# Edge scatter-add: two-pass one-hot sort, adjacency matmuls, guarded general path

A Trainium2 kernel in Tile, and a series of changes to it. Each change is traced through the code, then its result is given.

The kernel adds `node_features[src]` into row `dst` of the output for 65536 edges. `_fast` routes edges with one-hot matmuls in two passes: six parts q place them by destination block, then eight groups g place them by source block. Each of 32 slots builds 128×128 edge-count blocks on TensorE and multiplies them with `xr`, which holds the features as two float32r parts. VectorE makes keys and one-hots, GpSimd makes payloads and part of the running counts, and ScalarE evacuates PSUM; Tile's semaphores and tag slots order them under `tc.manual_schedule()`. `flag` detects bucket overflow, and `_general` then recomputes everything with indirect DMAs.

## The reference

~~~python
import numpy as np
def setup_inputs():
    num_nodes, num_edges, dim = 4096, 65536, 128
    src = np.random.randint(0, num_nodes, size=num_edges)
    dst = np.random.randint(0, num_nodes, size=num_edges)
    return {
        "node_features": np.random.randn(num_nodes, dim).astype(np.float32),
        "edge_index_src": src.astype(np.int32),
        "edge_index_dst": dst.astype(np.int32),
    }
def reference(node_features: np.ndarray, edge_index_src: np.ndarray,
              edge_index_dst: np.ndarray) -> np.ndarray:
    num_nodes, dim = node_features.shape
    output = np.zeros((num_nodes, dim), dtype=np.float32)
    for i in range(len(edge_index_src)):
        output[edge_index_dst[i]] += node_features[edge_index_src[i]]
    return output
import numpy as _np_drawn
_drawn = setup_inputs
def setup_inputs():
    _np_drawn.random.seed(219964988)
    return _drawn()
~~~

## The kernel

This version passes the check below.

~~~python
from contextlib import ExitStack
import concourse.bass as bass
import concourse.tile as tile
from concourse import bass_utils, mybir
from concourse._compat import with_exitstack
from concourse.masks import make_identity, make_lower_triangular
P = 128
F32 = mybir.dt.float32
F32R = mybir.dt.float32r
BF16 = mybir.dt.bfloat16
I32 = mybir.dt.int32
U16 = mybir.dt.uint16
OP = mybir.AluOpType
AX = mybir.AxisListType
NB = 32
NCH = 24
NJ = 22
NH = NCH // 2
NQ = NCH // 4
QH = NQ // 2
CODE0 = 0x2000
BIG = 4096.0
GROUPS = (4,) * 8
WARM = 38
LATER = (1, 3)
WHOLE = (1, 2)
STEPS = {1: (1, 1), 3: (2,), 4: (2,), 5: (2,)}
for _g in range(3, 8):
    for _s in (4 * _g - 10, 4 * _g - 9, 4 * _g - 8, 4 * _g - 4, 4 * _g - 3):
        STEPS[_s] = STEPS.get(_s, ()) + (_g,)
WIN = ((0, 7, 0, 64), (7, 14, 4, 100), (14, NJ, 20, P))
@with_exitstack
def kernel_body(
    ctx: ExitStack,
    tc: tile.TileContext,
    node_features: bass.AP,
    edge_index_src: bass.AP,
    edge_index_dst: bass.AP,
    out: bass.AP,
):
    nc = tc.nc
    N, D = node_features.shape
    E = edge_index_src.shape[0]
    T = E // P
    src32 = edge_index_src.tensor.reshape([E]).bitcast(I32)
    dst32 = edge_index_dst.tensor.reshape([E]).bitcast(I32)
    cst = ctx.enter_context(tc.tile_pool(name="cst", bufs=1))
    flagp = ctx.enter_context(tc.tile_pool(name="flagp", bufs=1))
    fmax = flagp.tile([P, 16], F32, name="fmax")
    flag_i = flagp.tile([1, 1], I32, name="flag_i")
    ident = cst.tile([P, P], F32, name="ident")
    make_identity(nc, ident[:])
    with ExitStack() as fast:
        fast.enter_context(tc.manual_schedule())
        _fast(fast, tc, node_features, src32, dst32, out, ident, fmax, flag_i, T)
    over = nc.values_load(flag_i[0:1, 0:1], min_val=0, max_val=1)
    with tc.If(over > 0):
        _general(tc, node_features, edge_index_src, edge_index_dst, out, ident)
def _fast(ctx, tc, X, src32, dst32, out, ident, fmax, flag_i, T):
    nc = tc.nc
    V, S, G, PE = nc.vector, nc.scalar, nc.gpsimd, nc.tensor
    COPY = mybir.ActivationFunctionType.Copy
    RELU = mybir.ActivationFunctionType.Relu
    sb1 = ctx.enter_context(tc.tile_pool(name="sb1", bufs=1))
    sb2 = ctx.enter_context(tc.tile_pool(name="sb2", bufs=2))
    ps = ctx.enter_context(tc.tile_pool(name="ps", bufs=2, space=bass.MemoryType.PSUM))
    NT = NCH * NJ
    raw = sb1.tile([P, 5 * NT], I32, name="raw", tag="c1")
    rawd = raw[:, :2 * NT].rearrange("p (t w) -> p t w", w=2)
    raws = raw[:, 2 * NT:4 * NT].rearrange("p (t w) -> p t w", w=2)
    code_i = raw[:, 4 * NT:].bitcast(U16)[:, :NT]
    sblk_i = raw[:, 4 * NT:].bitcast(U16)[:, NT:]
    QN = [(T // 4 + NQ - 1 - q) // NQ for q in range(NQ)]
    runs = [(0, 1), (1, 2), (2, NQ)]
    assert QN[0] <= NJ and sum(QN) * 4 == T
    assert all(QN[q] == QN[a] for a, b in runs for q in range(a, b))
    for a, b in runs:
        at, n = 8 * sum(QN[:a]), 4 * QN[a]
        for queue, of, to in ((nc.sync, dst32, rawd), (nc.scalar, src32, raws)):
            queue.dma_start(
                out=to.rearrange("p (q n) w -> p q n w", q=NQ)[:, a:b, :n],
                in_=bass.AP(of, at, [[2 * T, P], [2 * n, b - a], [2, n], [1, 2]]))
    for t, v in ((rawd, 4096), (raws, 0)):
        for a, b in runs:
            if QN[a] < NJ:
                V.memset(t.rearrange("p (q n) w -> p q n w", q=NQ)[:, a:b, 4 * QN[a]:], v)
    NX = 4
    BX = NB // NX
    xft = sb1.tile([P, NX, BX, P], F32, name="xf", tag="F")
    xf = [xft[:, i] for i in range(NX)]
    def load_x():
        V.memset(xft[:, :, 0, :1], 0.0)
        for i in range(NX):
            nc.sync.dma_start(out=xf[i], in_=X[i * BX * P:(i + 1) * BX * P, :].rearrange(
                "(s p) f -> p s f", p=P))
    identb = sb1.tile([P, P], BF16, name="identb")
    before = sb1.tile([P, P], BF16, name="before")
    ones = sb1.tile([P, P], BF16, name="ones")
    early2 = sb1.tile([P, 2 * P], BF16, name="early2")
    early = early2[:, :P]
    lists = sb1.tile([P, 4], BF16, name="lists")
    dests = sb1.tile([P, 4], BF16, name="dests")
    minus = sb1.tile([P, 1], F32, name="minus")
    one = sb1.tile([P, 1], F32, name="one")
    iota = sb1.tile([P, P], U16, name="iota")
    iotas = sb1.tile([P, P], U16, name="iotas")
    G.memset(ones[:], 1.0)
    p1 = [sb1.tile([P, 2, NJ, P], BF16, name=f"p1{i}", tag=f"t2{i}") for i in range(2)]
    for t in p1:
        for j0, j1, m0, m1 in WIN:
            if m0 > 0:
                V.memset(t[:, :, j0:j1, :m0], 0.0)
            if m1 < P:
                V.memset(t[:, :, j0:j1, m1:], 0.0)
    V.tensor_copy(out=identb[:], in_=ident[:])
    def keep_busy(n):
        psw = ps.tile([P, 512], F32, name="psw", tag="psA", bufs=4)
        for i in range(n):
            PE.matmul(out=psw[:, :P], lhsT=ones[:], rhs=ones[:], start=True, stop=True)
    keep_busy(WARM)
    loaded = sb1.tile([P, 1], F32, name="loaded")
    S.activation(out=loaded[:], in_=ones[:, :1], func=RELU)
    G.affine_select(out=before[:], in_=ones[:], pattern=[[1, P]], base=0,
                    channel_multiplier=-1, compare_op=OP.is_gt, fill=0.0)
    G.affine_select(out=early[:], in_=before[:], pattern=[[1, P]], base=0,
                    channel_multiplier=-1, compare_op=OP.not_equal, fill=BIG)
    G.memset(early2[:, P:], 1.0)
    G.memset(minus[:], -BIG)
    G.memset(one[:], 1.0)
    G.iota(iota[:], pattern=[[1, P]], base=0, channel_multiplier=0)
    G.iota(iotas[:], pattern=[[1, P]], base=CODE0 >> 7, channel_multiplier=0)
    iota4 = sb1.tile([P, NB, 4], U16, name="iota4")
    G.iota(iota4[:], pattern=[[1, NB], [0, 4]], base=1, channel_multiplier=0)
    iotax = sb1.tile([P, NB // 2, 2], U16, name="iotax")
    G.iota(iotax[:], pattern=[[2, NB // 2], [-1, 2]], base=1, channel_multiplier=0)
    psi = ps.tile([P, 4, P // 2], I32, name="psi", tag="psi", bufs=1)
    V.tensor_copy(out=psi[:, 0], in_=iota[:].bitcast(I32))
    def selectors():
        with nc.allow_low_precision(reason="zeros and ones"):
            for t, by in ((lists, "p (k b) -> p k b"), (dests, "p (b k) -> p k b")):
                V.tensor_reduce(out=t[:], in_=identb[:].rearrange(by, k=4), op=OP.add, axis=AX.X)
    def more_iotas(which):
        for i, t in which:
            V.tensor_copy(out=psi[:, i, :t.shape[1] // 2], in_=t.bitcast(I32))
    piota, piotas = psi[:, 0].bitcast(U16), psi[:, 1].bitcast(U16)
    pswap = psi[:, 3].bitcast(U16)
    p2a = sb1.tile([P, 2, NCH, P], BF16, name="p2a")
    NL = NJ * 4
    d_lo = raw[:, :2 * NT].bitcast(U16).rearrange("p (t w) -> p t w", w=4)[:, :, 0]
    s_lo = raw[:, 2 * NT:4 * NT].bitcast(U16).rearrange("p (t w) -> p t w", w=4)[:, :, 0]
    kd = sb1.tile([P, NQ, NL, 2], U16, name="kd", tag="K0")
    kab = sb1.tile([P, NQ, NL], F32, name="kab", tag="K1")
    def by_quad(t):
        return t.rearrange("p (q j l) -> p q j l", q=NQ, l=4)
    def dst_keys(q):
        V.tensor_single_scalar(
            out=kd[:, q].rearrange("p (j l) k -> p j l k", l=4),
            in_=by_quad(d_lo)[:, q, :, :, None].to_broadcast([P, NJ, 4, 2]),
            scalar=7, op=OP.logical_shift_right)
    def codes():
        V.tensor_scalar(out=code_i, in0=s_lo, scalar1=127, scalar2=7,
                        op0=OP.bitwise_and, op1=OP.logical_shift_left)
        V.scalar_tensor_tensor(out=code_i, in0=d_lo, scalar=127, in1=code_i,
                               op0=OP.bitwise_and, op1=OP.bitwise_or)
        V.tensor_single_scalar(out=sblk_i, in_=s_lo, scalar=7, op=OP.logical_shift_right)
    def words(a, b):
        ts = slice(a * NL, b * NL)
        to = kab[:].rearrange("p q n -> p (q n)")
        for dt, k, v, bias in ((U16, 1, code_i, CODE0), (BF16, 0, sblk_i, 1)):
            S.activation(out=to.bitcast(dt).rearrange("p (n k) -> p n k", k=2)[:, ts, k],
                         in_=v[:, ts], func=COPY, bias=float(bias))
    xr = [sb1.tile([P, NB // 2, 2, P], F32R, name=f"xr{h}") for h in range(2)]
    def x_part(i, v, hs=(0, 1)):
        blks = slice(i % 2 * BX, (i % 2 + 1) * BX)
        if v == 0:
            S.copy(out=xr[i // 2][:, blks, 0, :], in_=xf[i])
        else:
            for h in hs:
                bs = slice(i % 2 * BX + h * BX // 2, i % 2 * BX + (h + 1) * BX // 2)
                G.tensor_tensor(out=xr[i // 2][:, bs, 1, :], op=OP.subtract,
                                in0=xf[i][:, h * BX // 2:(h + 1) * BX // 2],
                                in1=xr[i // 2][:, bs, 0, :])
    oh1, sums, rank1, v1 = {}, {}, {}, {}
    def onehot(dst, keys2, n, m=P, io=None, m0=0):
        io = (piota if io is None else io)[:, None, m0:m0 + m].to_broadcast([P, n, m])
        V.tensor_tensor(
            out=dst.rearrange("p i (m k) -> p i m k", k=2),
            in0=io.rearrange("p i (m k) -> p i m k", k=2),
            in1=keys2[:, :, None, :].to_broadcast([P, n, m // 2, 2]), op=OP.is_equal)
    def oh1q(q):
        return oh1[q // 2][:, q % 2]
    def buckets1(q):
        if q % 2 == 0:
            oh1[q // 2] = sb1.tile([P, 2, NL, NB], BF16, name="oh1", tag=f"o{q // 2}")
        onehot(oh1q(q), kd[:, q], NL, NB, io=pswap if q % 2 else piota)
    def column_sums1(q):
        pst = ps.tile([P, 512], F32, name="pst", tag=("ps2", "pso")[q % 2], bufs=1)
        for j in range(NJ):
            PE.matmul(out=pst[:, j:j + 1],
                      lhsT=oh1q(q)[:, 4 * j:4 * j + 4, :].rearrange("p l b -> p (l b)"),
                      rhs=ones[:, :1], start=True, stop=True)
        sums[q] = pst
    def scan(q):
        pst = sums[q]
        if q == 0:
            sums[q] = sb1.tile([P, NJ], BF16, name="sums1")
        else:
            sums[q] = sb2.tile([P, NJ], F32, name="sums")
        V.tensor_tensor_scan(out=sums[q][:], data0=ones[:, :NJ], data1=pst[:, :NJ],
                             initial=-BIG if q else 0.0, op0=OP.mult, op1=OP.add)
    def before_by_two(oh, cum, biases):
        psc = ps.tile([P, 512], F32, name="psc", tag="psA", bufs=4)
        for i in range(len(biases)):
            at = 2 * i * P
            PE.matmul(out=psc[:, at:at + 2 * P], lhsT=oh[:, 2 * i], rhs=early2[:],
                      start=True, stop=False)
            PE.matmul(out=psc[:, at + P:at + 2 * P], lhsT=oh[:, 2 * i + 1], rhs=early2[:, :P],
                      start=False, stop=True)
        for i, bias in enumerate(biases):
            S.activation(out=cum[:, 2 * i:2 * i + 2].rearrange("p j e -> p (j e)"),
                         in_=psc[:, 2 * i * P:2 * (i + 1) * P], func=RELU, bias=bias)
    def counts_by_two(q):
        cum = sb1.tile([P, NJ, P], BF16, name="cum", tag=f"c{q % 2}")
        col = oh1q(q).rearrange("p (j l) b -> p j (l b)", l=4)
        for j0 in range(0, NJ, 4):
            js = range(j0, min(j0 + 4, NJ))
            before_by_two(col[:, j0:js.stop], cum[:, j0:js.stop],
                          [sums[q][:, j - 1:j] if j else minus[:] for j in js[::2]])
            yield
        psr = ps.tile([P, 512], F32, name="psr", tag="psA", bufs=4)
        for j in range(NJ):
            PE.matmul(out=psr[:, 4 * j:4 * j + 4], lhsT=cum[:, j], rhs=lists[:],
                      start=True, stop=True)
        take_ranks(q, psr)
    def take_ranks(q, psr):
        rank1[q] = sb2.tile([P, 4, NJ, 2], BF16, name="rank1", bufs=3)
        for k in range(2):
            S.copy(out=rank1[q][:, :, :, k], in_=psr[:, :NL].rearrange("p (j l) -> p l j", l=4))
    def counts(q):
        cum = sb1.tile([P, NB, NL], BF16, name="cum", tag=f"c{q % 2}")
        for j0 in range(0, NJ, 4):
            n = min(4, NJ - j0)
            psc = ps.tile([P, 512], F32, name="psc", tag="psA", bufs=4)
            PE.matmul(out=psc[:, :n * P], lhsT=early[:],
                      rhs=oh1q(q)[:, 4 * j0:4 * (j0 + n), :].rearrange("p t b -> p (t b)"),
                      start=True, stop=j0 + n == 1)
            for j in range(max(j0, 1), j0 + n):
                PE.matmul(out=psc[:, (j - j0) * P:(j - j0 + 1) * P],
                          lhsT=sums[q][:, j - 1:j].to_broadcast([P, P]), rhs=identb[:],
                          start=False, stop=j == j0 + n - 1)
            S.activation(out=cum[:, :, 4 * j0:4 * (j0 + n)], func=RELU, bias=minus[:],
                         in_=psc[:, :n * P].rearrange("p (t b) -> p b t", b=NB))
            yield
        psr = ps.tile([P, 512], F32, name="psr", tag="psA", bufs=4)
        for b in range(NB):
            PE.matmul(out=psr[:, :NL], lhsT=identb[:], rhs=cum[:, b, :],
                      start=b == 0, stop=b == NB - 1)
        take_ranks(q, psr)
    def count(q, n=99):
        for _ in range(n):
            next(counting[q], None)
    counting = [counts_by_two(q) if q else counts(q) for q in range(NQ)]
    def spread1(q):
        v1[q] = sb1.tile([P, NL, NB], F32, name="v1", tag=f"A{q % 2}")
        for l in range(4):
            G.tensor_tensor(out=v1[q][:, l::4], in0=oh1q(q)[:, l::4], op=OP.mult,
                            in1=kab[:, q, l::4, None].to_broadcast([P, NJ, NB]))
    def place(q):
        at = (q % 2 * QH + q // 2) * 4
        return slice(at, at + 4)
    sa = sb1.tile([P, NCH, NB], BF16, name="sa")
    sbk = sb1.tile([P, NCH, NB], BF16, name="sbk")
    def move1(q, meanwhile):
        tag, bufs = ("psA", 4) if q == NQ - 2 else ("misc", 1)
        psm = ps.tile([P, 512], F32, name="psm", tag=tag, bufs=bufs)
        for l in range(4):
            t = p1[l // 2]
            n = QN[q]
            for j0, j1, m0, m1 in WIN:
                j1 = min(j1, n)
                onehot(t[:, l % 2, j0:j1, m0:m1], rank1[q][:, l, j0:j1], j1 - j0, m1 - m0, m0=m0)
            meanwhile(l)
            for j in range(n):
                PE.matmul(out=psm[:, l * 64:(l + 1) * 64], lhsT=t[:, l % 2, j, :],
                          rhs=v1[q][:, 4 * j + l].bitcast(BF16),
                          start=j == 0, stop=j == n - 1)
        pv = psm[:, :256].rearrange("p (l b k) -> p l b k", l=4, k=2)
        S.copy(out=sbk[:, place(q), :], in_=pv[:, :, :, 0])
        S.copy(out=sa[:, place(q), :], in_=pv[:, :, :, 1])
    done = []
    def evacuate(k, pso):
        res = sb2.tile([P, 512], F32, name="res")
        S.copy(out=res[:], in_=pso[:])
        done.append((k, res))
    def finish():
        for k, res in done:
            psx = ps.tile([P, 512], F32, name="psx", tag="misc", bufs=1)
            for i in range(4):
                PE.transpose(psx[:, i * P:(i + 1) * P], res[:, i * P:(i + 1) * P], ident[:])
            rows = sb2.tile([P, 4, P], F32, name="rows", bufs=1)
            S.copy(out=rows[:].rearrange("p i f -> p (i f)"), in_=psx[:])
            nc.sync.dma_start(
                out=out[4 * k * P:4 * (k + 1) * P, :].rearrange("(i p) f -> p i f", p=P),
                in_=rows[:])
        done.clear()
    def leave(k, pso):
        res = sb2.tile([P, 512], F32, name="res")
        rows = sb2.tile([P, 4, P], F32, name="rows", bufs=1)
        parts = [(0, S.copy, nc.sync, "misc"), (1, V.tensor_copy, nc.scalar, "ps2")]
        for h, copy, _, _ in parts:
            copy(out=res[:, h * 256:(h + 1) * 256], in_=pso[:, h * 256:(h + 1) * 256])
        for h, copy, queue, tag in parts:
            psx = ps.tile([P, 512], F32, name="psx", tag=tag, bufs=1)
            for i in range(2):
                at = (2 * h + i) * P
                PE.transpose(psx[:, i * P:(i + 1) * P], res[:, at:at + P], ident[:])
            copy(out=rows[:, 2 * h:2 * h + 2].rearrange("p i f -> p (i f)"), in_=psx[:, :256])
            queue.dma_start(
                out=out[(4 * k + 2 * h) * P:(4 * k + 2 * h + 2) * P, :].rearrange(
                    "(i p) f -> p i f", p=P), in_=rows[:, 2 * h:2 * h + 2])
    dst_keys(0)
    buckets1(0)
    load_x()
    column_sums1(0)
    keep_busy(6)
    more_iotas([(1, iotas[:]), (2, iota4[:].rearrange("p s k -> p (s k)"))])
    scan(0)
    selectors()
    more_iotas([(3, iotax[:].rearrange("p s k -> p (s k)"))])
    for q in range(1, NQ):
        dst_keys(q)
    codes()
    buckets1(1)
    count(0, 4)
    words(0, 1)
    spread1(0)
    count(0, 2)
    words(1, NQ)
    keep_busy(16)
    column_sums1(1)
    spread1(1)
    buckets1(2)
    count(0)
    scan(1)
    column_sums1(2)
    buckets1(3)
    count(1, 6)
    scan(2)
    column_sums1(3)
    keys2 = {}
    p2b = [p2a[:, 0], p2a[:, 1]]
    rank2 = sb1.tile([P, len(GROUPS), 2, NCH, 2, 2], BF16, name="rank2")
    T0 = {}
    def start0():
        T0["o"] = sb1.tile([P, NCH, NB, 4], BF16, name="oh0", tag="oh0")
        both = sb1.tile([P, 2, NCH, NB, 4], BF16, name="vc0", tag="o0")
        T0["v"], T0["c"] = both[:, 0], both[:, 1]
        T0["s"] = sb1.tile([P, NCH], F32, name="sums0")
        T0["r"] = rank2[:, 0]
        T0["p"] = ps.tile([P, 512], F32, name="pst0", tag="pso", bufs=1)
        T0["x"] = ps.tile([P, 512], F32, name="ps0", tag="ps2", bufs=1)
    def keys0(q):
        cs = place(q)
        V.tensor_tensor(
            out=T0["o"][:, cs], op=OP.is_equal,
            in0=psi[:, 2].bitcast(U16).rearrange("p (s k) -> p s k", k=4)[
                :, None].to_broadcast([P, 4, NB, 4]),
            in1=sbk[:, cs, None, :4].to_broadcast([P, 4, NB, 4]))
    def payloads0(q):
        cs = place(q)
        G.tensor_tensor(
            out=T0["v"][:, cs], in0=T0["o"][:, cs], op=OP.mult,
            in1=sa[:, cs, None, :4].to_broadcast([P, 4, NB, 4]))
    def sums0(q):
        cs = place(q)
        for c in range(cs.start, cs.stop):
            PE.matmul(out=T0["p"][:, c:c + 1], rhs=ones[:, :1], start=True, stop=True,
                      lhsT=T0["o"][:, c].rearrange("p s k -> p (s k)"))
    def scan0(q):
        cs = slice(place(q).start // NH * NH, place(q).stop)
        V.tensor_tensor_scan(out=T0["s"][:, cs], data0=ones[:, :cs.stop - cs.start], initial=-BIG,
                             data1=T0["p"][:, cs], op0=OP.mult, op1=OP.add)
    def counts0(q):
        cs = place(q)
        before_by_two(T0["o"][:, cs].rearrange("p c s k -> p c (s k)"),
                      T0["c"][:, cs].rearrange("p c s k -> p c (s k)"),
                      [T0["s"][:, c - 1:c] if c % NH else minus[:]
                       for c in range(cs.start, cs.stop, 2)])
    def ranks0(cs, psr, halves=1):
        n = cs.stop - cs.start
        psr = psr[:, :halves * 4 * n]
        to = T0["r"].rearrange("p j (h c) u k -> p h c j u k", h=2)
        h0 = cs.start // NH
        at = slice(cs.start % NH, cs.start % NH + n)
        for h in range(halves):
            for c in range(n):
                PE.matmul(out=psr[:, 4 * (n * h + c):4 * (n * h + c) + 4], rhs=dests[:],
                          lhsT=T0["c"][:, (h0 + h) * NH + at.start + c].rearrange("p s k -> p (s k)"),
                          start=True, stop=True)
        for h in range(halves):
            for k in range(2):
                S.copy(out=to[:, h0 + h, at, :, :, k],
                       in_=psr[:, 4 * n * h:4 * n * (h + 1)].rearrange(
                           "p (c j u) -> p c j u", j=2, u=2))
    def ranks0_apart(cs):
        ranks0(cs, ps.tile([P, 512], F32, name="psr0", tag="psA", bufs=4))
    def pair_onehot(t, r, cs):
        onehot(t[:, cs].rearrange("p c (u m) -> p (c u) m", u=2),
               r[:, cs].rearrange("p c u k -> p (c u) k"), 2 * (cs.stop - cs.start), 64)
    def permute0(j, cs):
        pair_onehot(p2b[j], T0["r"][:, j], cs)
    def permuted0(j, spans):
        for c in [c for span in spans for c in range(span.start, span.stop)]:
            at = (c // NH * 2 + j) * 64
            PE.matmul(out=T0["x"][:, at:at + 64], lhsT=p2b[j][:, c, :],
                      rhs=T0["v"][:, c, :, 2 * j:2 * j + 2], start="x0" not in T0,
                      stop=c == last0.stop - 1, skip_group_check=True)
            T0["x0"] = True
    def take_pairs(pa, x):
        x = x.rearrange("p (a j s u) -> p a j s u", a=2, j=2, u=2)
        d = pa.rearrange("p (s j a) -> p a j s", j=2, a=2)
        S.copy(out=d[:64], in_=x[:64, :, :, :, 0])
        for a in range(2):
            S.copy(out=d[64:, 1 - a], in_=x[64:, a, :, :, 1])
    def put_keys(k, pa):
        ks = [sb2.tile([P, 4 * NB, 2], U16, name=n) for n in ("slo2", "dlo2")]
        pau = pa.bitcast(U16).rearrange("p (n w) -> p n w", w=2)[:, :, 1:].to_broadcast([P, 4 * NB, 2])
        for t, arg, op in zip(ks, (7, 127), (OP.logical_shift_right, OP.bitwise_and)):
            V.tensor_single_scalar(out=t[:], in_=pau, scalar=arg, op=op)
        keys2[k] = ks
    last0 = place(NQ - 1)
    EARLY0 = (slice(0, 8), slice(NH, NH + 8))
    def beside(q, l):
        if (q, l) == (2, 2):
            start0()
            keys0(0)
            keys0(1)
        if (q, l) == (2, 3):
            sums0(0)
            sums0(1)
        if (q, l) == (3, 0):
            scan0(0)
            scan0(1)
            counts0(0)
            counts0(1)
        if (q, l) in ((3, 2), (4, 2), (5, 2)):
            keys0(q - 1)
        if (q, l) in ((3, 3), (4, 3), (5, 3)):
            sums0(q - 1)
        if (q, l) in ((4, 0), (5, 0)):
            scan0(q - 2)
            counts0(q - 2)
        if (q, l) == (5, 0):
            for p in range(4):
                payloads0(p)
        if (q, l) == (5, 1):
            x_part(2, 0)
        if (q, l) == (5, 2):
            ranks0(EARLY0[0], T0["x"][:, 384:], 2)
            x_part(0, 1, (0,))
            payloads0(4)
        if (q, l) == (5, 3):
            x_part(3, 0)
    def during(q):
        def step(l):
            beside(q, l)
            if l == 0:
                if 1 <= q < NQ - 3:
                    column_sums1(q + 3)
                return
            if l == 1 and q + 1 < NQ:
                count(q + 1)
            if l == 1:
                if q + 3 < NQ:
                    scan(q + 3)
            if q + 2 < NQ:
                count(q + 2, 2)
        return step
    for q in range(NQ):
        if q == NQ - 1:
            p2c = sb1.tile([P, 2, NCH, P], BF16, name="p2c", tag="o2")
            p2b += [p2c[:, 0], p2c[:, 1]]
        move1(q, during(q))
        if q + 4 < NQ:
            buckets1(q + 4)
        if q in (3, 4):
            x_part(q - 3, 0)
        if q + 2 < NQ:
            spread1(q + 2)
    first = [sum(GROUPS[:g]) for g in range(len(GROUPS))]
    owed = {}
    def pass2(g):
        d0 = first[g]
        T2 = {}
        def tiles():
            T2["o"] = sb1.tile([P, NCH, NB, 4], BF16, name="oh2", tag=("o1", "c0")[g % 2])
        def flat(k, h=None):
            t = T2[k][:].rearrange("p c s k -> p c (s k)")
            return t if h is None else t.rearrange("p (h c) w -> p h c w", h=2)
        def counted():
            T2["c"] = sb1.tile([P, NCH, NB, 4], BF16, name="cum2", tag=("o0", "oh0")[g % 2])
        def buckets(c0=0, c1=NCH):
            if "o" not in T2:
                tiles()
            V.tensor_tensor(
                out=T2["o"][:, c0:c1], op=OP.is_equal,
                in0=psi[:, 2].bitcast(U16).rearrange("p (s k) -> p s k", k=4)[
                    :, None].to_broadcast([P, c1 - c0, NB, 4]),
                in1=sbk[:, c0:c1, None, d0:d0 + 4].to_broadcast([P, c1 - c0, NB, 4]))
        def payloads():
            T2["v"] = sb1.tile([P, NCH, NB, 4], BF16, name="v2", tag=("F", "c1")[g % 2])
            for c in range(0, NCH, 4):
                G.tensor_tensor(out=T2["v"][:, c:c + 4], in0=T2["o"][:, c:c + 4], op=OP.mult,
                                in1=sa[:, c:c + 4, None, d0:d0 + 4].to_broadcast([P, 4, NB, 4]))
        def two_chunks():
            T2["t"] = sb1.tile([P, NH, P], BF16, name="two2", tag="two2")
            oh = flat("o").rearrange("p (i t) w -> p i t w", t=2)
            for i in range(0, NH, 4):
                G.tensor_tensor(out=T2["t"][:, i:i + 4], in0=oh[:, i:i + 4, 0],
                                in1=oh[:, i:i + 4, 1], op=OP.add)
        def before_all():
            counted()
            psb = ps.tile([P, 512], F32, name="psb", tag="misc", bufs=1)
            of = T2["t"] if "t" in T2 else flat("o")
            n = of.shape[1] // 2
            for c in range(2 * n):
                h = c // n
                PE.matmul(out=psb[:, h * P:(h + 1) * P], lhsT=before[:], rhs=of[:, c],
                          start=c % n == 0, stop=c % n == n - 1)
            S.copy(out=flat("c", 2)[:, :, 0], in_=psb[:, :2 * P].rearrange("p (h w) -> p h w", h=2))
        def running():
            cum, oh = flat("c", 2), flat("o", 2)
            for c in range(1, NH):
                G.tensor_tensor(out=cum[:, :, c], in0=cum[:, :, c - 1], in1=oh[:, :, c - 1], op=OP.add)
        def running_by_two():
            cum = flat("c", 2)
            two = T2["t"][:].rearrange("p (h i) w -> p h i w", h=2)
            for i in range(1, NH // 2):
                G.tensor_tensor(out=cum[:, :, 2 * i], in0=cum[:, :, 2 * i - 2], in1=two[:, :, i - 1],
                                op=OP.add)
            cum, oh = [flat(k).rearrange("p (i t) w -> p i t w", t=2) for k in "co"]
            for i in range(0, NH, 4):
                G.tensor_tensor(out=cum[:, i:i + 4, 1], in0=cum[:, i:i + 4, 0],
                                in1=oh[:, i:i + 4, 0], op=OP.add)
        def masked():
            for c in range(0, NCH, 4):
                G.tensor_tensor(out=flat("c")[:, c:c + 4], in0=flat("c")[:, c:c + 4],
                                in1=flat("o")[:, c:c + 4], op=OP.mult)
        def halves():
            if g in WHOLE:
                return
            V.tensor_tensor(out=T2["c"][:, :, :NB // 2], in0=T2["c"][:, :, :NB // 2],
                            in1=T2["c"][:, :, NB // 2:], op=OP.add)
        def ranks():
            psr = ps.tile([P, 512], F32, name="psr2", tag="ps2", bufs=1)
            n = NB if g in WHOLE else NB // 2
            for b in range(n):
                PE.matmul(out=psr[:, :4 * NCH], lhsT=identb[:], rhs=T2["c"][:, :, b, :],
                          start=b == 0, stop=b == n - 1)
            T2["r"] = rank2[:, g]
            for k in range(2):
                S.copy(out=T2["r"][:, :, :, :, k],
                       in_=psr[:, :4 * NCH].rearrange("p (c j u) -> p j c u", j=2, u=2))
        def permutations(j):
            pair_onehot(p2b[d0 // 2 % 4 + j], T2["r"][:, j], slice(0, NCH))
        def permuted(j):
            if j == 0:
                T2["ps2"] = ps.tile([P, 512], F32, name="ps2", tag="ps2", bufs=1)
            ps2 = T2["ps2"]
            for c in range(NCH):
                at = (c // NH * 2 + j) * 64
                PE.matmul(out=ps2[:, at:at + 64], lhsT=p2b[d0 // 2 % 4 + j][:, c, :],
                          rhs=T2["v"][:, c, :, 2 * j:2 * j + 2],
                          start=c % NH == 0, stop=c % NH == NH - 1)
            if j == 1:
                take_pairs(ps2[:, 8 * NB:8 * NB + P], ps2[:, :8 * NB])
        def quad_keys():
            put_keys(g, T2["ps2"][:, 8 * NB:8 * NB + P])
        def column_sums():
            T2["p"] = ps.tile([P, 512], F32, name="pst2", tag="misc", bufs=1)
            for c in range(NCH):
                PE.matmul(out=T2["p"][:, c:c + 1], lhsT=flat("o")[:, c], rhs=ones[:, :1],
                          start=True, stop=True)
        def sums_to_each():
            T2["s"] = sb2.tile([P, NCH], BF16, name="sums2")
            for h in range(2):
                cs = slice(h * NH, (h + 1) * NH)
                V.tensor_tensor_scan(out=T2["s"][:, cs], data0=ones[:, :NH], initial=0.0,
                                     data1=T2["p"][:, cs], op0=OP.mult, op1=OP.add)
        def counts():
            counted()
            for c0 in range(0, NCH, 4):
                yield
                psc = ps.tile([P, 512], F32, name="psc2", tag="psA", bufs=4)
                cs = [c for c in range(c0, c0 + 4) if c % NH]
                PE.matmul(out=psc[:], lhsT=early[:], start=True, stop=False,
                          rhs=flat("o")[:, c0:c0 + 4].rearrange("p c w -> p (c w)"))
                for c in cs:
                    PE.matmul(out=psc[:, (c - c0) * P:(c - c0 + 1) * P],
                              lhsT=T2["s"][:, c - 1:c].to_broadcast([P, P]), rhs=identb[:],
                              start=False, stop=c == cs[-1])
                S.activation(out=flat("c")[:, c0:c0 + 4].rearrange("p c w -> p (c w)"),
                             in_=psc[:], func=RELU, bias=minus[:])
        def each(*fs):
            return lambda: [f() for f in fs]
        pairs = [(lambda: permutations(0), lambda: permuted(0)),
                 (lambda: permutations(1), lambda: permuted(1), quad_keys)]
        if g == 1:
            return [(buckets, payloads, column_sums), (sums_to_each, counts),
                    (halves, ranks)] + pairs
        if g == 2:
            return [(buckets, before_all),
                    (each(running, lambda: x_part(3, 1), masked), payloads),
                    (halves, ranks)] + pairs
        both = tuple(each(*fs) for fs in zip(*[p[:2] for p in pairs])) + pairs[1][2:]
        ahead = owed.pop(g - 1, lambda: None)
        fs = [running_by_two, masked]
        if g in (3, 4):
            owed[g] = payloads
        else:
            fs.append(payloads)
        return [(each(buckets, two_chunks, ahead),), (lambda: None, before_all), (each(*fs),),
                (halves, ranks), both]
    def onehots(slot):
        oh = sb1.tile([P, 2, 4 * 8, P], BF16, name="oh", tag=f"t2{slot % 2}")
        at = slot % 4 * 32
        parts = ((0, 16), (16, 16)) if slot < 5 else ((0, 32),)
        for i, n in ((0, 8), (8, 8), (16, 16)) if slot == 0 else parts:
            if i == 16 and slot == 0:
                buckets_2()
            for k, io in ((0, piotas), (1, piota)):
                onehot(oh[:, k, i:i + n], keys2[slot // 4][k][:, at + i:at + i + n], n, io=io)
        return oh
    def blocks(k, oh, a):
        psa = ps.tile([P, 512], F32, name="psa", tag="psA", bufs=4)
        for i in range(4):
            PE.matmul(out=psa[:, i * P:(i + 1) * P], lhsT=oh[:, 0, 4 * k + i, :],
                      rhs=oh[:, 1, 4 * k + i, :], start=True, stop=True)
        S.copy(out=a[:, k, :], in_=psa[:])
    def product(k, slot, a, pso):
        s = slot % 4 * 8 + k
        for v in range(2):
            PE.matmul(out=pso[:], lhsT=xr[s // 16][:, s % 16, v, :], rhs=a[:, k, :],
                      start=s == 0 and v == 0, stop=s == NB - 1 and v == 1)
    def flag():
        ng = len(GROUPS)
        full = sb1.tile([P, NCH * NB], BF16, name="full", tag="o0")
        V.tensor_single_scalar(out=full[:], in_=sbk[:].rearrange("p c b -> p (c b)"), scalar=0.5,
                               op=OP.is_gt)
        V.tensor_reduce(out=fmax[:, ng:ng + 1], in_=full[:], op=OP.add, axis=AX.X)
        V.tensor_reduce(out=fmax[:, :ng], op=OP.max, axis=AX.X,
                        in_=rank2[:].rearrange("p g j c u k -> p g (j c u) k")[..., 0])
        V.tensor_scalar(out=fmax[:, :ng], in0=fmax[:, :ng], scalar1=63.5, scalar2=float(2 * P * T),
                        op0=OP.is_gt, op1=OP.mult)
        fall = sb1.tile([P, 1], F32, name="fall")
        V.tensor_reduce(out=fall[:], in_=fmax[:, :ng + 1], op=OP.add, axis=AX.X)
        return fall
    def flag_of_all(fall):
        psf = ps.tile([P, 512], F32, name="psf", tag="misc", bufs=1)
        PE.matmul(out=psf[:1, :1], lhsT=fall[:], rhs=one[:], start=True, stop=True)
        V.tensor_single_scalar(out=flag_i[:], in_=psf[:1, :1], scalar=float(P * T),
                               op=OP.not_equal)
    todo = [[]] + [pass2(g) for g in range(1, len(GROUPS))]
    def run(fs):
        for f in fs:
            f()
    buckets_1, payloads_1, column_sums_1 = todo[1].pop(0)
    sums_1, counts_1 = todo[1].pop(0)
    halves_1, ranks_1 = todo[1].pop(0)
    buckets_2, before_all_2 = todo[2].pop(0)
    running_2, payloads_2 = todo[2].pop(0)
    scan0(4)
    counts0(4)
    keep_busy(12)
    for cs in EARLY0:
        permute0(0, cs)
    keys0(NQ - 1)
    payloads0(NQ - 1)
    x_part(0, 1, (1,))
    sums0(NQ - 1)
    x_part(1, 1)
    buckets_1(8, 12)
    scan0(NQ - 1)
    counts0(NQ - 1)
    ranks0_apart(place(4))
    permuted0(0, EARLY0)
    ranks0_apart(last0)
    for cs in EARLY0:
        permute0(1, cs)
    permuted0(1, EARLY0)
    for cs in (place(4), last0):
        for j in range(2):
            permute0(j, cs)
            permuted0(j, (cs,))
    buckets_1(0, 8)
    pa0 = T0["x"][:, 8 * NB:8 * NB + P]
    take_pairs(pa0, T0["x"][:, :8 * NB])
    buckets_1(12, NCH)
    payloads_1()
    x_part(2, 1)
    keep_busy(18)
    column_sums_1()
    keep_busy(4)
    put_keys(0, pa0)
    sums_1()
    counting_1 = counts_1()
    next(counting_1)
    oh = onehots(0)
    slots = NB
    prev, pso = None, None
    late = {}
    for slot in range(slots):
        for f in late.pop(slot, ()):
            f()
        steps = [todo[g].pop(0) for g in STEPS.get(slot, ())]
        late[slot + 2] = [f for st in steps for f in st[2:]]
        cur = oh
        if slot + 1 < slots:
            oh = onehots(slot + 1)
        if slot == 0:
            halves_1()
        if slot - 1 not in LATER and slot != 1:
            run(st[0] for st in steps)
        a = sb1.tile([P, 8, 4 * P], F32R, name="a", tag=f"A{slot % 2}")
        if slot % 4 == 0:
            pso = ps.tile([P, 512], F32, name="pso", tag="pso", bufs=1)
        if slot == 0:
            for i in range(2):
                next(counting_1)
            for k in range(4):
                blocks(k, cur, a)
            for k in range(4):
                product(k, slot, a, pso)
                next(counting_1, None)
            before_all_2()
            running_2()
        else:
            for k in range(4):
                blocks(k, cur, a)
        if slot == 1:
            ranks_1()
            run(st[0] for st in steps)
        if slot > 1:
            for k in range(4, 8):
                product(k, *prev)
            if prev[0] % 4 == 3:
                evacuate(prev[0] // 4, prev[2])
        for k in range(4, 8):
            blocks(k, cur, a)
        if slot - 1 in LATER:
            run(later)
            run(st[0] for st in steps)
        if slot == 2:
            payloads_2()
        for k in range(4, 8) if slot == 0 else range(4):
            product(k, slot, a, pso)
        finish()
        later = [st[1] for st in steps if len(st) > 1]
        if slot not in LATER:
            run(later)
        prev = (slot, a, pso)
        if slot == slots - 4:
            fall = flag()
        if slot == slots - 2:
            flag_of_all(fall)
    assert not any(todo[1:])
    for k in range(4, 8):
        product(k, *prev)
    leave(prev[0] // 4, prev[2])
def _general(tc, X, edge_src, edge_dst, out, ident):
    nc = tc.nc
    N, D = X.shape
    E = edge_src.shape[0]
    with ExitStack() as ctx:
        sb = ctx.enter_context(tc.tile_pool(name="gsb", bufs=1))
        ps = ctx.enter_context(tc.tile_pool(name="gps", bufs=1, space=bass.MemoryType.PSUM))
        strictL = sb.tile([P, P], F32, name="strictL")
        make_lower_triangular(nc, strictL[:], val=1.0, diag=False)
        zt = sb.tile([P, D], F32, name="zt")
        nc.vector.memset(zt[:], 0.0)
        for i in range(N // P):
            nc.gpsimd.dma_start(out=out[i * P:(i + 1) * P, :], in_=zt[:])
        idx = []
        for name, e in (("src", edge_src), ("dst", edge_dst)):
            h = e.tensor.reshape([E]).bitcast(I32)
            idx.append(bass.AP(h, 0, [[2 * P, E // P], [2, P], [1, 1]]))
        with tc.For_i(0, E // P, 1) as j:
            src_col = sb.tile([P, 1], I32, name="src_col")
            dst_col = sb.tile([P, 1], I32, name="dst_col")
            nc.gpsimd.dma_start(out=src_col[:], in_=idx[0][bass.ds(j, 1)].rearrange("o p w -> (o p) w"))
            nc.gpsimd.dma_start(out=dst_col[:], in_=idx[1][bass.ds(j, 1)].rearrange("o p w -> (o p) w"))
            rows = sb.tile([P, D], F32, name="rows")
            nc.gpsimd.indirect_dma_start(
                out=rows[:], out_offset=None, in_=X[:, :],
                in_offset=bass.IndirectOffsetOnAxis(ap=src_col[:, :1], axis=0))
            dst_f = sb.tile([P, 1], F32, name="dst_f")
            nc.vector.tensor_copy(out=dst_f[:], in_=dst_col[:])
            dst_t = ps.tile([P, P], F32, name="dst_t")
            nc.tensor.transpose(out=dst_t[:], in_=dst_f[:].to_broadcast([P, P]), identity=ident[:])
            dst_row = sb.tile([P, P], F32, name="dst_row")
            nc.vector.tensor_copy(out=dst_row[:], in_=dst_t[:])
            same = sb.tile([P, P], F32, name="same")
            nc.vector.tensor_tensor(out=same[:], in0=dst_f[:].to_broadcast([P, P]),
                                    in1=dst_row[:], op=OP.is_equal)
            earlier = sb.tile([P, P], F32, name="earlier")
            nc.vector.tensor_tensor(out=earlier[:], in0=same[:], in1=strictL[:], op=OP.mult)
            cnt = sb.tile([P, 1], F32, name="cnt")
            nc.vector.tensor_reduce(out=cnt[:], in_=earlier[:], op=OP.add, axis=AX.X)
            first = sb.tile([P, 1], F32, name="first")
            nc.vector.tensor_single_scalar(out=first[:], in_=cnt[:], scalar=0.0, op=OP.is_equal)
            sums = ps.tile([P, D], F32, name="sums")
            nc.tensor.matmul(out=sums[:], lhsT=same[:], rhs=rows[:], start=True, stop=True)
            m = sb.tile([P, D], F32, name="m")
            nc.vector.tensor_copy(out=m[:], in_=sums[:])
            use_f = sb.tile([P, 1], F32, name="use_f")
            nc.vector.tensor_scalar(out=use_f[:], in0=dst_f[:], scalar1=float(-N), scalar2=None,
                                    op0=OP.add)
            nc.vector.tensor_scalar(out=use_f[:], in0=use_f[:], scalar1=first[:, :1],
                                    scalar2=float(N), op0=OP.mult, op1=OP.add)
            use = sb.tile([P, 1], I32, name="use")
            nc.vector.tensor_copy(out=use[:], in_=use_f[:])
            nc.gpsimd.indirect_dma_start(
                out=out[:, :], out_offset=bass.IndirectOffsetOnAxis(ap=use[:, :1], axis=0),
                in_=m[:], in_offset=None, compute_op=OP.add, bounds_check=N - 1,
                oob_is_err=False)
_INS = ['node_features', 'edge_index_src', 'edge_index_dst']
_OUTS = [((4096, 128), 'float32')]
def kernel(**inputs):
    import numpy as _np
    import concourse.bacc as _bacc
    import concourse.tile as _tile
    from concourse import mybir as _mybir
    from concourse.bass_utils import run_bass_kernel_spmd as _run
    nc = _bacc.Bacc("TRN2", target_bir_lowering=False, num_devices=1)
    arrays, args = {}, []
    for name in _INS:
        a = _np.ascontiguousarray(inputs[name])
        if a.dtype.kind in "iu":
            a = a.astype(_np.int64)
        arrays[f"in_{name}_dram"] = a
        args.append(nc.dram_tensor(f"in_{name}_dram", a.shape, _mybir.dt.from_np(a.dtype), kind="ExternalInput").ap())
    for i, (shape, dtype) in enumerate(_OUTS):
        dt = _mybir.dt.from_np(_np.dtype(dtype))
        args.append(nc.dram_tensor(f"out_{i}_dram", shape, dt, kind="ExternalOutput").ap())
    with _tile.TileContext(nc) as tc:
        kernel_body(tc, *args)
    r = _run(nc, [arrays], core_ids=[0])
    got = tuple(r.results[0][f"out_{i}_dram"] for i in range(len(_OUTS)))
    return got[0]
~~~

## The check

Each version is built for the chip and then run in the instruction-level simulator with its race detector on. The run must end, and the outputs must be finite and agree with the reference within bounds. A version can fail by a data race (a PSUM bank conflict among them), a semaphore race, a deadlock, NaN or inf, wrong values, a read of memory that it has not written, or a refusal by the build. The simulator fills memory that was never written with NaN and refuses most reads of bytes that still belong to an earlier tile. Tile gives a tile its slot at its first write; tiles of one tag take their slots in the order in which the code first writes them, while other ready work may be reordered; a deadlock over slots is found when the kernel is built.

## Change 1, to the kernel above

~~~diff
--- before.py
+++ after.py
@@ -259,7 +259,7 @@
     def count(q, n=99):
         for _ in range(n):
             next(counting[q], None)
-    counting = [counts_by_two(q) if q else counts(q) for q in range(NQ)]
+    counting = [counts(q) for q in range(NQ)]
     def spread1(q):
         v1[q] = sb1.tile([P, NL, NB], F32, name="v1", tag=f"A{q % 2}")
         for l in range(4):
@@ -325,7 +325,6 @@
     keep_busy(6)
     more_iotas([(1, iotas[:]), (2, iota4[:].rearrange("p s k -> p (s k)"))])
     scan(0)
-    selectors()
     more_iotas([(3, iotax[:].rearrange("p s k -> p (s k)"))])
     for q in range(1, NQ):
         dst_keys(q)
@@ -355,7 +354,7 @@
         T0["o"] = sb1.tile([P, NCH, NB, 4], BF16, name="oh0", tag="oh0")
         both = sb1.tile([P, 2, NCH, NB, 4], BF16, name="vc0", tag="o0")
         T0["v"], T0["c"] = both[:, 0], both[:, 1]
-        T0["s"] = sb1.tile([P, NCH], F32, name="sums0")
+        T0["s"] = sb1.tile([P, NCH], BF16, name="sums0")
         T0["r"] = rank2[:, 0]
         T0["p"] = ps.tile([P, 512], F32, name="pst0", tag="pso", bufs=1)
         T0["x"] = ps.tile([P, 512], F32, name="ps0", tag="ps2", bufs=1)
~~~

The change builds every generator in `counting` from `counts`, drops the call of `selectors()`, and makes the `sums0` tile BF16. Two things are to be checked: whether the `sums[q]` that `scan` leaves for q of 1 and above has the dtype and the offset that `counts` needs, and whether `dests` is written before `ranks0` reads it.

`scan` makes `sums[q]` a BF16 tile with `initial` 0.0 only for q = 0. For q of 1 to 5 it is `sb2.tile([P, NJ], F32, name="sums")` and the scan starts at -BIG. `counts` passes it as `lhsT=sums[q][:, j - 1:j].to_broadcast([P, P])` against `rhs=identb[:]`, a BF16 tile. All calls of `count(0, ...)` pair BF16 with BF16. `count(1, 6)` enters `counts(1)`: at j0 = 0 the `early` matmul is BF16 on both sides, and the next, j = 1, pairs float32 with BF16. A matmul may not mix a 32-bit with a 16-bit input, so the build refuses it while the code is traced. The offset does not fit either: BIG - BIG - BIG plus a count is negative, and `RELU` would zero it.

`dests` is written only in `selectors`, whose one call is removed, and `ranks0` multiplies by `dests[:]`. That fault, and the BF16 `sums0`, whose steps just below 4096 are 16, sit in code traced after `count(1, 6)`, so the mixed matmul is met first.

Verdict: the build refuses it.

Result: the version was refused by the build.

~~~text
AssertionError: matmul: lhsT has dtype dt.float32 and rhs dt.bfloat16; when either input is float32 or float32r both must have the same dtype (the compiler back end fails NEFF generation with NCC_IBIR034 "Mixing of 32-bit and non-32-bit Matmult inputs not supported"); tensor_copy one operand into a tile of the other's dtype
  line 55, in kernel_body: _fast(fast, tc, node_features, src32, dst32, out, ident, fmax, flag_i, T)
  line 346, in _fast: count(1, 6)
  line 261, in count: next(counting[q], None)
  line 248, in counts: PE.matmul(out=psc[:, (j - j0) * P:(j - j0 + 1) * P],
~~~

## Change 2, to the kernel above

~~~diff
--- before.py
+++ after.py
@@ -157,12 +157,14 @@
             out=kd[:, q].rearrange("p (j l) k -> p j l k", l=4),
             in_=by_quad(d_lo)[:, q, :, :, None].to_broadcast([P, NJ, 4, 2]),
             scalar=7, op=OP.logical_shift_right)
-    def codes():
-        V.tensor_scalar(out=code_i, in0=s_lo, scalar1=127, scalar2=7,
+    def codes(a, b):
+        ts = slice(a * NL, b * NL)
+        V.tensor_scalar(out=code_i[:, ts], in0=s_lo[:, ts], scalar1=127, scalar2=7,
                         op0=OP.bitwise_and, op1=OP.logical_shift_left)
-        V.scalar_tensor_tensor(out=code_i, in0=d_lo, scalar=127, in1=code_i,
+        V.scalar_tensor_tensor(out=code_i[:, ts], in0=d_lo[:, ts], scalar=127, in1=code_i[:, ts],
                                op0=OP.bitwise_and, op1=OP.bitwise_or)
-        V.tensor_single_scalar(out=sblk_i, in_=s_lo, scalar=7, op=OP.logical_shift_right)
+        V.tensor_single_scalar(out=sblk_i[:, ts], in_=s_lo[:, ts], scalar=7,
+                               op=OP.logical_shift_right)
     def words(a, b):
         ts = slice(a * NL, b * NL)
         to = kab[:].rearrange("p q n -> p (q n)")
@@ -205,7 +207,7 @@
         if q == 0:
             sums[q] = sb1.tile([P, NJ], BF16, name="sums1")
         else:
-            sums[q] = sb2.tile([P, NJ], F32, name="sums")
+            sums[q] = sb2.tile([P, NJ], F32, name="sums", bufs=3)
         V.tensor_tensor_scan(out=sums[q][:], data0=ones[:, :NJ], data1=pst[:, :NJ],
                              initial=-BIG if q else 0.0, op0=OP.mult, op1=OP.add)
     def before_by_two(oh, cum, biases):
@@ -323,28 +325,29 @@
     load_x()
     column_sums1(0)
     keep_busy(6)
-    more_iotas([(1, iotas[:]), (2, iota4[:].rearrange("p s k -> p (s k)"))])
+    more_iotas([(1, iotas[:]), (2, iota4[:].rearrange("p s k -> p (s k)")),
+                (3, iotax[:].rearrange("p s k -> p (s k)"))])
+    codes(0, 2)
+    words(0, 2)
+    spread1(0)
     scan(0)
-    selectors()
-    more_iotas([(3, iotax[:].rearrange("p s k -> p (s k)"))])
-    for q in range(1, NQ):
+    dst_keys(1)
+    buckets1(1)
+    spread1(1)
+    for q in range(2, NQ):
         dst_keys(q)
-    codes()
-    buckets1(1)
-    count(0, 4)
-    words(0, 1)
-    spread1(0)
-    count(0, 2)
-    words(1, NQ)
-    keep_busy(16)
+    count(0, 6)
     column_sums1(1)
-    spread1(1)
+    scan(1)
+    codes(2, NQ)
+    keep_busy(8)
     buckets1(2)
+    count(1, 2)
     count(0)
-    scan(1)
     column_sums1(2)
+    words(2, NQ)
     buckets1(3)
-    count(1, 6)
+    count(1, 4)
     scan(2)
     column_sums1(3)
     keys2 = {}
~~~

The change splits `codes` into ranges, gives `sums` three buffers, reorders the setup around `count(0, 6)`, and drops the call of `selectors()`. Two things are to be checked: whether `lists` and `dests` are written before `counts_by_two` and `ranks0` read them, and whether `words(2, NQ)` reads `raw` before the `cum` of `count(1, 2)` takes the slot of tag `c1`.

`lists` and `dests` have one writer, `selectors`, and its only call is removed. The matmuls with `rhs=lists[:]` in `counts_by_two` and `rhs=dests[:]` in `ranks0` would read tiles that nothing wrote.

`raw` and the `cum` of q = 1 share the one slot of tag `c1`. `count(1, 2)` issues the ScalarE activation that first writes `cum`; it waits until `raw` is released. `raw` is still to be read by the two activations of `words(2, NQ)`, issued later, after `column_sums1(2)`, also on ScalarE. That queue is strict FIFO (the Trainium skill, "PSUM — Partial Sum Buffer"), and `tc.manual_schedule()` keeps the code's order. So `cum` waits for `raw`, `raw` for `words`, and `words` for the activation ahead of it.

TensorE then fills the four `psA` slots: two `psc` of `count(1, 2)`, the `psr` of `count(0)`, the first `psc` of `count(1, 4)`. ScalarE drains them all, so the next `psc` waits too. The `lists` matmuls need a finished `cum`, so the circle closes before them.

Verdict: it deadlocks.

Result: the version deadlocked.

~~~text
DeadlockException: Deadlock detected!
Tile cum_317 (needed by I-323, InstActivation from kernel.py::222) is waiting for a slot of tag 'c1' of pool 'sb1' (bufs=1); all of that tag's slots are held by raw_79.
Tile psc_401 (needed by I-402, InstMatmult from kernel.py::217) is waiting for a slot of tag 'psA' of pool 'ps' (bufs=4); all of that tag's slots are held by psc_318, psc_325, psc_394, psr_332.
If the tiles on a line above must be live at the same time, raise bufs= for their tag or give some of them another tag.
  line 848, in kernel: with _tile.TileContext(nc) as tc:
~~~

## Change 3, to the kernel above

~~~diff
--- before.py
+++ after.py
@@ -136,12 +136,18 @@
     psi = ps.tile([P, 4, P // 2], I32, name="psi", tag="psi", bufs=1)
     V.tensor_copy(out=psi[:, 0], in_=iota[:].bitcast(I32))
     def selectors():
-        with nc.allow_low_precision(reason="zeros and ones"):
-            for t, by in ((lists, "p (k b) -> p k b"), (dests, "p (b k) -> p k b")):
-                V.tensor_reduce(out=t[:], in_=identb[:].rearrange(by, k=4), op=OP.add, axis=AX.X)
+        G.affine_select(out=lists[:], in_=ones[:, :4], pattern=[[-32, 4]], base=1,
+                        channel_multiplier=1, compare_op=OP.is_gt, fill=0.0)
+        G.affine_select(out=lists[:], in_=lists[:], pattern=[[32, 4]], base=32,
+                        channel_multiplier=-1, compare_op=OP.is_gt, fill=0.0)
+        t, n = identb, P // 2
+        while n >= 4:
+            to = dests if n == 4 else sb1.tile([P, n], BF16, name=f"fold{n}")
+            G.tensor_tensor(out=to[:], in0=t[:, :n], in1=t[:, n:], op=OP.add)
+            t, n = to, n // 2
     def more_iotas(which):
         for i, t in which:
-            V.tensor_copy(out=psi[:, i, :t.shape[1] // 2], in_=t.bitcast(I32))
+            S.copy(out=psi[:, i, :t.shape[1] // 2], in_=t.bitcast(I32))
     piota, piotas = psi[:, 0].bitcast(U16), psi[:, 1].bitcast(U16)
     pswap = psi[:, 3].bitcast(U16)
     p2a = sb1.tile([P, 2, NCH, P], BF16, name="p2a")
@@ -157,12 +163,14 @@
             out=kd[:, q].rearrange("p (j l) k -> p j l k", l=4),
             in_=by_quad(d_lo)[:, q, :, :, None].to_broadcast([P, NJ, 4, 2]),
             scalar=7, op=OP.logical_shift_right)
-    def codes():
-        V.tensor_scalar(out=code_i, in0=s_lo, scalar1=127, scalar2=7,
+    def codes(a, b):
+        ts = slice(a * NL, b * NL)
+        V.tensor_scalar(out=code_i[:, ts], in0=s_lo[:, ts], scalar1=127, scalar2=7,
                         op0=OP.bitwise_and, op1=OP.logical_shift_left)
-        V.scalar_tensor_tensor(out=code_i, in0=d_lo, scalar=127, in1=code_i,
+        V.scalar_tensor_tensor(out=code_i[:, ts], in0=d_lo[:, ts], scalar=127, in1=code_i[:, ts],
                                op0=OP.bitwise_and, op1=OP.bitwise_or)
-        V.tensor_single_scalar(out=sblk_i, in_=s_lo, scalar=7, op=OP.logical_shift_right)
+        V.tensor_single_scalar(out=sblk_i[:, ts], in_=s_lo[:, ts], scalar=7,
+                               op=OP.logical_shift_right)
     def words(a, b):
         ts = slice(a * NL, b * NL)
         to = kab[:].rearrange("p q n -> p (q n)")
@@ -205,7 +213,7 @@
         if q == 0:
             sums[q] = sb1.tile([P, NJ], BF16, name="sums1")
         else:
-            sums[q] = sb2.tile([P, NJ], F32, name="sums")
+            sums[q] = sb2.tile([P, NJ], F32, name="sums", bufs=3)
         V.tensor_tensor_scan(out=sums[q][:], data0=ones[:, :NJ], data1=pst[:, :NJ],
                              initial=-BIG if q else 0.0, op0=OP.mult, op1=OP.add)
     def before_by_two(oh, cum, biases):
@@ -318,33 +326,35 @@
             queue.dma_start(
                 out=out[(4 * k + 2 * h) * P:(4 * k + 2 * h + 2) * P, :].rearrange(
                     "(i p) f -> p i f", p=P), in_=rows[:, 2 * h:2 * h + 2])
+    selectors()
     dst_keys(0)
     buckets1(0)
     load_x()
     column_sums1(0)
     keep_busy(6)
-    more_iotas([(1, iotas[:]), (2, iota4[:].rearrange("p s k -> p (s k)"))])
+    more_iotas([(1, iotas[:]), (2, iota4[:].rearrange("p s k -> p (s k)")),
+                (3, iotax[:].rearrange("p s k -> p (s k)"))])
+    codes(0, 2)
+    words(0, 2)
+    spread1(0)
     scan(0)
-    selectors()
-    more_iotas([(3, iotax[:].rearrange("p s k -> p (s k)"))])
-    for q in range(1, NQ):
+    dst_keys(1)
+    buckets1(1)
+    spread1(1)
+    for q in range(2, NQ):
         dst_keys(q)
-    codes()
-    buckets1(1)
-    count(0, 4)
-    words(0, 1)
-    spread1(0)
-    count(0, 2)
-    words(1, NQ)
-    keep_busy(16)
+    count(0, 6)
     column_sums1(1)
-    spread1(1)
+    scan(1)
+    codes(2, NQ)
+    words(2, NQ)
+    keep_busy(8)
     buckets1(2)
+    count(1, 2)
     count(0)
-    scan(1)
     column_sums1(2)
     buckets1(3)
-    count(1, 6)
+    count(1, 4)
     scan(2)
     column_sums1(3)
     keys2 = {}
@@ -615,7 +625,7 @@
         both = tuple(each(*fs) for fs in zip(*[p[:2] for p in pairs])) + pairs[1][2:]
         ahead = owed.pop(g - 1, lambda: None)
         fs = [running_by_two, masked]
-        if g in (3, 4):
+        if g in (3, 4, 5):
             owed[g] = payloads
         else:
             fs.append(payloads)
~~~

The change moves `selectors` to GpSimd and `more_iotas` to ScalarE, splits `codes`, reorders the setup, gives `sums` three buffers, and defers `payloads` for group 5. Two things are to be checked: whether the selects and folds give `lists` and `dests` the values of the reductions, and whether every read of `raw` precedes the first write of the `cum` that shares tag `c1`.

The first select keeps a one where 1 + p - 32k > 0, that is p ≥ 32k. The second keeps it where 32 + 32k - p > 0, that is p < 32k + 32. `lists[p, k]` is therefore 1 exactly for p // 32 = k, the sum over `"p (k b) -> p k b"`. The loop adds halves at n = 64, 32, 16, 8 and 4, so `dests[p, k]` sums `identb` over columns equal to k modulo 4, which is `"p (b k) -> p k b"`. Each value is 0 or 1, exact in BF16.

`raw` is read by `dst_keys`, `codes` and `words`. All six `dst_keys` calls, `codes(0, 2)`, `words(0, 2)`, `codes(2, NQ)` and `words(2, NQ)` stand before `count(1, 2)`, whose activation first writes the `cum` of tag `c1`. `words` and that activation are both on ScalarE in this order, and `codes(2, NQ)` needs nothing from `cum`, so `raw` is released first. The ranges 0 to 176 and 176 to 528 fill `kab`. The deferred `payloads` of group 5 runs at slot 14, before its use at slot 17 and before group 7 takes tag `c0`, which holds the `oh2` it reads, at slot 18. The largest word that `more_iotas` copies on ScalarE is 191·65536 + 190 = 12517566, below 2^24, so even an FP32 path would keep it exact.

Verdict: it passes the check.

Result: the version passed the check.

## Change 4, to the kernel above

~~~diff
--- before.py
+++ after.py
@@ -136,12 +136,18 @@
     psi = ps.tile([P, 4, P // 2], I32, name="psi", tag="psi", bufs=1)
     V.tensor_copy(out=psi[:, 0], in_=iota[:].bitcast(I32))
     def selectors():
-        with nc.allow_low_precision(reason="zeros and ones"):
-            for t, by in ((lists, "p (k b) -> p k b"), (dests, "p (b k) -> p k b")):
-                V.tensor_reduce(out=t[:], in_=identb[:].rearrange(by, k=4), op=OP.add, axis=AX.X)
+        G.affine_select(out=lists[:], in_=ones[:, :4], pattern=[[-32, 4]], base=1,
+                        channel_multiplier=1, compare_op=OP.is_gt, fill=0.0)
+        G.affine_select(out=lists[:], in_=lists[:], pattern=[[32, 4]], base=32,
+                        channel_multiplier=-1, compare_op=OP.is_gt, fill=0.0)
+        t, n = identb, P // 2
+        while n >= 4:
+            to = dests if n == 4 else sb1.tile([P, n], BF16, name=f"fold{n}")
+            G.tensor_tensor(out=to[:], in0=t[:, :n], in1=t[:, n:], op=OP.add)
+            t, n = to, n // 2
     def more_iotas(which):
         for i, t in which:
-            V.tensor_copy(out=psi[:, i, :t.shape[1] // 2], in_=t.bitcast(I32))
+            S.copy(out=psi[:, i, :t.shape[1] // 2], in_=t.bitcast(I32))
     piota, piotas = psi[:, 0].bitcast(U16), psi[:, 1].bitcast(U16)
     pswap = psi[:, 3].bitcast(U16)
     p2a = sb1.tile([P, 2, NCH, P], BF16, name="p2a")
~~~

The change builds `lists` and `dests` on GpSimd with `affine_select` and folding additions, and lets ScalarE make the copies in `more_iotas`. Two things are to be checked: whether `lists` and `dests` equal what the reductions over `identb` gave, and whether `S.copy` carries each I32 word, two packed U16 values, into `psi` exactly.

With `compare_op=OP.is_gt`, `affine_select` keeps its input where base + channel_multiplier·p + pattern is above 0. For `lists` the first call keeps ones where 1 + p - 32k > 0 and the second where 32 + 32k - p > 0, so a one stays for 32k ≤ p < 32k + 32. That is the sum of `identb` over block k. The fold starts at n = 64 and writes 64, 32, 16, 8 and finally 4 columns into `dests`; each addition joins columns a multiple of 4 apart. `dests[p, k]` is thus 1 for p % 4 = k, as the second reduction gave. The results are 0 or 1, and the call still precedes `count(1, 6)` and `ranks0`.

`S.copy` reads I32 words and writes I32 words to `psi`, the 4-byte width that PSUM takes. ScalarE computes in FP32 (the Trainium skill, "ScalarE: Activation LUTs"), and even a copy through FP32 would keep integers below 2^24 = 16777216 exact. `iotas` runs from 64 to 191, so its largest word is 191·65536 + 190 = 12517566. `iota4` reaches a half of 32 and `iotax` one of 31, far smaller. Every packed pair arrives unchanged.

Verdict: it passes the check.

Result: the version passed the check.

## Change 5, on top of change 3

~~~diff
--- before.py
+++ after.py
@@ -353,6 +353,7 @@
     count(1, 2)
     count(0)
     column_sums1(2)
+    words(2, NQ)
     buckets1(3)
     count(1, 4)
     scan(2)
~~~

The change adds a second call of `words(2, NQ)` between `column_sums1(2)` and `buckets1(3)`. Two things are to be checked: whether `kab` for q of 2 and above holds the right words when `spread1` reads it, and whether `code_i` and `sblk_i` in `raw` still own the slot of tag `c1` when the added call reads them.

The `words(2, NQ)` after `codes(2, NQ)` already writes columns 176 to 528 of `kab`. The added call would write the same values from the same `code_i` and `sblk_i`. `spread1(2)` runs only after `move1(0)`, behind both calls, so the contents of `kab` are right in either case.

`code_i` and `sblk_i` are views of `raw`, which holds the only slot of tag `c1`. `count(1, 2)` comes before the added call and issues the activation whose output is the first write of the `cum` of q = 1, also tag `c1`. That write waits for the release of `raw`, which now waits for the added call's two activations. Both sit on ScalarE, a strict FIFO (the Trainium skill, "PSUM — Partial Sum Buffer"), behind the `cum` activation, and `tc.manual_schedule()` keeps that order. The circle is closed.

TensorE runs on until `psA` is full: two `psc` from `count(1, 2)`, the `psr` of `count(0)` and the `psc` for j0 = 8 make four. Only ScalarE empties them, so the `psc` for j0 = 12 gets no slot and the build finds a deadlock.

Verdict: it deadlocks.

Result: the version deadlocked.

~~~text
DeadlockException: Deadlock detected!
Tile cum_330 (needed by I-336, InstActivation from kernel.py::228) is waiting for a slot of tag 'c1' of pool 'sb1' (bufs=1); all of that tag's slots are held by raw_79.
Tile psc_414 (needed by I-415, InstMatmult from kernel.py::223) is waiting for a slot of tag 'psA' of pool 'ps' (bufs=4); all of that tag's slots are held by psc_331, psc_338, psc_407, psr_345.
If the tiles on a line above must be live at the same time, raise bufs= for their tag or give some of them another tag.
  line 856, in kernel: with _tile.TileContext(nc) as tc:
~~~

## Change 6, on top of change 3

~~~diff
--- before.py
+++ after.py
@@ -347,7 +347,6 @@
     column_sums1(1)
     scan(1)
     codes(2, NQ)
-    words(2, NQ)
     keep_busy(8)
     buckets1(2)
     count(1, 2)
~~~

The change removes the call of `words(2, NQ)` that followed `codes(2, NQ)`. Two things are to be checked: whether the part of `kab` for q of 2 and above is written before `spread1(q)` reads it, and whether `raw` has no access left when the `cum` of `count(1, 2)` takes the slot of tag `c1`.

`kab` is one tile of NQ·NL = 6·88 = 528 F32 columns, written only by `words`. With the call removed, `words(0, 2)` remains, whose `ts` is columns 0 to 176, parts q = 0 and 1. `spread1(0)` and `spread1(1)` read just those. At the end of the loop trip q = 0, `spread1(q + 2)` runs for q = 2 and GpSimd reads `kab[:, q, l::4, None]`, columns 176 to 264. No instruction wrote them. `kab` took its slot at the first `words` call, so the tile exists for the scheduler, and the unwritten columns come to light when the simulator executes the read. On a chip the payloads of parts 2 to 5 would be made from stale bytes.

`raw` is last accessed by `codes(2, NQ)` on VectorE, which stands before `count(1, 2)`. That work needs nothing from the `cum` of q = 1, so `raw` is released and `cum` takes the slot of tag `c1`. This place holds, and the run proceeds to the read of `kab`.

Verdict: it reads memory that it has not written, or goes out of bounds.

Result: the version read memory that it had not written, or went out of bounds.

~~~text
RuntimeError: Attempt to read data for sbuf tensor kab_169 (id: 28) accessed memory that's uninitialized
~~~

## Change 7, on top of change 3

~~~diff
--- before.py
+++ after.py
@@ -136,18 +136,12 @@
     psi = ps.tile([P, 4, P // 2], I32, name="psi", tag="psi", bufs=1)
     V.tensor_copy(out=psi[:, 0], in_=iota[:].bitcast(I32))
     def selectors():
-        G.affine_select(out=lists[:], in_=ones[:, :4], pattern=[[-32, 4]], base=1,
-                        channel_multiplier=1, compare_op=OP.is_gt, fill=0.0)
-        G.affine_select(out=lists[:], in_=lists[:], pattern=[[32, 4]], base=32,
-                        channel_multiplier=-1, compare_op=OP.is_gt, fill=0.0)
-        t, n = identb, P // 2
-        while n >= 4:
-            to = dests if n == 4 else sb1.tile([P, n], BF16, name=f"fold{n}")
-            G.tensor_tensor(out=to[:], in0=t[:, :n], in1=t[:, n:], op=OP.add)
-            t, n = to, n // 2
+        with nc.allow_low_precision(reason="zeros and ones"):
+            for t, by in ((lists, "p (k b) -> p k b"), (dests, "p (b k) -> p k b")):
+                V.tensor_reduce(out=t[:], in_=identb[:].rearrange(by, k=4), op=OP.add, axis=AX.X)
     def more_iotas(which):
         for i, t in which:
-            S.copy(out=psi[:, i, :t.shape[1] // 2], in_=t.bitcast(I32))
+            V.tensor_copy(out=psi[:, i, :t.shape[1] // 2], in_=t.bitcast(I32))
     piota, piotas = psi[:, 0].bitcast(U16), psi[:, 1].bitcast(U16)
     pswap = psi[:, 3].bitcast(U16)
     p2a = sb1.tile([P, 2, NCH, P], BF16, name="p2a")
~~~

The change returns the bodies of `selectors` and `more_iotas` to VectorE, as reductions over `identb` and `tensor_copy`, and keeps the order of the calls. Two things are to be checked: whether `identb` is written before the early `selectors()` reduces it into `lists` and `dests`, and whether each row of `psi` is filled before `buckets1`, `keys0` and `onehots` read it.

`V.tensor_copy(out=identb[:], in_=ident[:])` stands in the setup, ahead of `keep_busy(WARM)` and of the early `selectors()`. The two reductions read `identb` on the same engine, and Tile tracks that read after write. Each sums 32 entries of which at most one is 1, so `lists[p, k]` marks p // 32 = k and `dests[p, k]` marks p % 4 = k, exact in BF16. The readers, the closing matmuls of `counts_by_two` and those of `ranks0`, come after.

Row 0 of `psi` is copied in the setup and serves `buckets1(0)`. The single `more_iotas` call fills rows 1, 2 and 3 before `buckets1(1)`, the first reader of `pswap`; `keys0` reads row 2 and `onehots` row 1 later still. Rows 1 and 2 get 64 words, the 128 U16 values their readers take, and row 3 gets 16 words for the 32 values of `onehot` with m = NB. The largest word, 191·65536 + 190, is below 2^24, so even an FP32 path would copy it exactly. `words(2, NQ)` still precedes `count(1, 2)`, so tag `c1` is free in time.

Verdict: it passes the check.

Result: the version passed the check.
